# A change to a kernel

A Trainium2 kernel in Tile. Each change is traced through the code before it is run; then its result is given, and at the end why.

## The inputs

From the reference program:

~~~python
D_MODEL = 1024
BATCH = 1
SEQ = 512
DEPTH = 2
N_CONV_LAYERS = DEPTH // 2
N_ATTN_LAYERS = DEPTH - N_CONV_LAYERS
CONV_WIDTH = 3
HEAD_DIM = 64
N_HEADS = D_MODEL // HEAD_DIM
BRANCHES = ((128, 1), (512, 4), (2048, 16))
N_BRANCHES = len(BRANCHES)
Q_WIDTH = N_BRANCHES * N_HEADS * HEAD_DIM
D_FF = -(-8 * D_MODEL // (3 * 256)) * 256
ROPE_THETA = 10000.0
RMS_EPS = 1e-6
NEG_INF = -1e30
kernel_name = "yoco_shortconv_dilated_attention_trunk"
_drawn_inputs = setup_inputs
def setup_inputs(seed: int = 0) -> dict:
    key = jax.random.key(seed)
    ks = jax.random.split(key, 20)
    f32 = jnp.float32
    def w(k, shape, fan_in):
        return jax.random.normal(k, shape, f32) * (fan_in ** -0.5)
    def gain(k, shape):
        return 1.0 + 0.05 * jax.random.normal(k, shape, f32)
    x = jax.random.normal(ks[0], (BATCH, SEQ, D_MODEL), f32)
    offset = jax.random.randint(ks[1], (BATCH, 1), 0, 4096, dtype=jnp.int32)
    positions = offset + jnp.arange(SEQ, dtype=jnp.int32)[None, :]
    nA, nB = N_CONV_LAYERS, N_ATTN_LAYERS
    return {
        "x": x,
        "positions": positions,
        "mix_norm_pre": gain(ks[2], (DEPTH, D_MODEL)),
        "mix_norm_post": gain(ks[3], (DEPTH, D_MODEL)),
        "ffn_norm_pre": gain(ks[4], (DEPTH, D_MODEL)),
        "ffn_norm_post": gain(ks[5], (DEPTH, D_MODEL)),
        "ffn_w_gate_up": w(ks[6], (DEPTH, D_MODEL, 2 * D_FF), D_MODEL),
        "ffn_w_down": w(ks[7], (DEPTH, D_FF, D_MODEL), D_FF),
        "conv_w_in": w(ks[8], (nA, D_MODEL, 3 * D_MODEL), D_MODEL),
        "conv_w": w(ks[9], (nA, CONV_WIDTH, D_MODEL), CONV_WIDTH),
        "conv_w_out": w(ks[10], (nA, D_MODEL, D_MODEL), D_MODEL),
        "kv_norm": gain(ks[11], (D_MODEL,)),
        "w_kv": w(ks[12], (D_MODEL, 2 * Q_WIDTH), D_MODEL),
        "w_q": w(ks[13], (nB, D_MODEL, Q_WIDTH), D_MODEL),
        "w_o": w(ks[14], (nB, N_HEADS * HEAD_DIM, D_MODEL), N_HEADS * HEAD_DIM),
    }
def setup_inputs(seed=0):
    import zlib
    import numpy as np
    out = dict(_drawn_inputs(seed))
    spreads = {}
    factors = {}
    for name, (base, spread) in spreads.items():
        noise = np.random.default_rng([zlib.crc32(name.encode()), seed]).standard_normal(out[name].shape)
        drawn = base * np.exp(spread * noise) if base else spread * noise
        out[name] = __import__('jax').numpy.asarray(drawn.astype(out[name].dtype))
    for name, factor in factors.items():
        out[name] = (out[name] * factor).astype(out[name].dtype)
    return out
~~~

## The kernel

This version passes the check below.

~~~python
from contextlib import ExitStack, contextmanager, nullcontext
import concourse.bass as bass
import concourse.tile as tile
from concourse import mybir
from concourse._compat import with_exitstack
F32 = mybir.dt.float32
F32R = mybir.dt.float32r
BF16 = mybir.dt.bfloat16
I32 = mybir.dt.int32
U32 = mybir.dt.uint32
AF = mybir.ActivationFunctionType
ALU = mybir.AluOpType
P = 128
T = 512
NT = T // P
D = 1024
KT = D // P
DFF = 2816
NF = DFF // P
HD = 64
NH = 16
NB = 3
QW = NB * NH * HD
NG = 4
EPS = 1e-6
LINE = 256
MAGIC = 12582912.0
RS = (27.0 / 1024.0) ** (1.0 / 15.0)
PI_IN = 3.1415925
TWO_PI = (6.28125, 0.0019350051879882812, 3.0199159819573507e-07)
@with_exitstack
def trunk(
    ctx: ExitStack,
    tc: tile.TileContext,
    x: bass.AP,
    positions: bass.AP,
    mix_norm_pre: bass.AP,
    mix_norm_post: bass.AP,
    ffn_norm_pre: bass.AP,
    ffn_norm_post: bass.AP,
    ffn_w_gate_up: bass.AP,
    ffn_w_down: bass.AP,
    conv_w_in: bass.AP,
    conv_w: bass.AP,
    conv_w_out: bass.AP,
    kv_norm: bass.AP,
    w_kv: bass.AP,
    w_q: bass.AP,
    w_o: bass.AP,
    consts: bass.AP,
    out: bass.AP,
):
    nc = tc.nc
    PSUM = bass.MemoryType.PSUM
    keep = ctx.enter_context(tc.tile_pool(name="keep", bufs=1))
    wp = ctx.enter_context(tc.tile_pool(name="wp", bufs=2))
    dram = ctx.enter_context(tc.tile_pool(name="dram", bufs=2, space=bass.MemoryType.DRAM))
    psum = ctx.enter_context(tc.tile_pool(name="psum", bufs=4, space=PSUM))
    xp = [keep.tile([P, KT * T], F32R, name=n, align_bytes=LINE) for n in ("xh", "xl")]
    xh, xl = (t.rearrange("p (t k n) -> p t k n", t=NT, n=P) for t in xp)
    zh, zl = (t.rearrange("p (k r j) -> p k r j", k=KT, r=4) for t in xp)
    TJ = P // 4
    h = keep.tile([P, NT, D], F32, name="h")
    ident = keep.tile([P, P], F32, name="ident")
    cst = keep.tile([P, 576], F32, name="cst")
    invf, sgn = cst[:, 0:1], cst[:, 1:2]
    maskA, maskB = cst[:, 2:258], cst[:, 258:514]
    cos = keep.tile([P, T], F32, name="cos")
    sin = keep.tile([P, T], F32, name="sin")
    cols = keep.tile([P, 64], F32, name="cols")
    taps, gq, gkv = cols[:, 0:24], cols[:, 24:32], cols[:, 32:40]
    mhalf = keep.tile([P, 1], F32, name="mhalf")
    nc.vector.memset(mhalf, -0.5)
    def bank(tag, name):
        return psum.tile([P, T], F32, tag=tag, name=name)
    def split(hi, lo, src):
        return [nc.scalar.copy(hi, src).ins,
                nc.vector.tensor_tensor(lo, src, hi.bitcast(F32), ALU.subtract).ins]
    latest = []
    def load(src, a, b):
        raw = wp.tile([P, a, b], F32, tag="raw", name="raw")
        latest[:] = [nc.sync.dma_start(raw, src).ins]
        return raw
    def parts(src, gain=None, pool=wp, bufs=6):
        _, a, b = src.shape
        wh = pool.tile([P, a, b], F32R, tag="wh", name="wh", bufs=bufs, align_bytes=LINE)
        wl = pool.tile([P, a, b], F32R, tag="wl", name="wl", bufs=bufs, align_bytes=LINE)
        if gain is None:
            split(wh, wl, src)
            return wh, wl
        for i in range(a):
            g = gain[:, i:i + 1]
            nc.scalar.mul(wh[:, i], src[:, i], g)
            nc.vector.scalar_tensor_tensor(
                wl[:, i], src[:, i], g, wh[:, i].bitcast(F32), ALU.mult, ALU.subtract)
        return wh, wl
    def gained(raw, gain):
        return [parts(raw[:, k:k + 4], gain[:, k:k + 4]) for k in (0, 4)]
    def load_cols(w, c0):
        return load(w[:, c0:c0 + 256].rearrange("(k p) n -> p k n", p=P), KT, 256)
    traced = []
    def strict(op, *args, **kwargs):
        with tc.issue_after(traced[0]) if traced else nullcontext():
            traced[:] = [op(*args, **kwargs).ins]
    def feature_mm(jobs, t0, t1, attn, fill=None):
        outs = []
        for ps, _ in jobs:
            if attn:
                ps = ps.rearrange("p (r j) -> p r j", r=4)[:, :, t0 * TJ:t1 * TJ]
            else:
                ps = ps[:, t0 * P:t1 * P].rearrange("p (t n) -> p t n", n=P)
            outs.append(ps)
        x = [z[:, :, :, t0 * TJ:t1 * TJ] for z in (zh, zl)] if attn else [
            z[:, t0:t1].rearrange("p t k n -> p k t n") for z in (xh, xl)]
        todo = [(k, p) for k in range(KT) for p in range(3)]
        if t1 - t0 < NT:
            todo.sort(key=lambda kp: kp[1])
        for i, (k, p) in enumerate(todo):
            if fill and i == len(todo) // 2:
                fill()
            for ps, (_, w) in zip(outs, jobs):
                args = ps, w(p == 1, k), x[p == 2][:, k]
                kwargs = {"start": i == 0, "stop": i == len(todo) - 1}
                if fill:
                    strict(nc.tensor.matmul, *args, **kwargs)
                else:
                    nc.tensor.matmul(*args, **kwargs)
    @contextmanager
    def behind(marks):
        with ExitStack() as stack:
            for m in marks:
                stack.enter_context(tc.issue_after(m))
            yield
    def feature_mms(makers, between=None, attn=False, marks=((),) * 4, fill=None):
        half = NT // 2
        if between is None:
            pairs = [m() for m in makers]
            for i in range(0, len(pairs), 2):
                feature_mm(pairs[i:i + 2], 0, NT, attn, fill)
            return [ps for ps, _ in pairs]
        pairs = []
        for i in range(len(makers)):
            if i % 2 == 0:
                for m, mark in zip(makers[i:i + 2], marks[i:i + 2]):
                    with behind(mark):
                        pairs.append(m())
            feature_mm([pairs[i]], 0, half, attn)
            for f in between[i]:
                f()
        for i in range(0, len(pairs), 2):
            feature_mm(pairs[i:i + 2], half, NT, attn)
        return [ps for ps, _ in pairs]
    def makers(tag, raw, gain=None):
        ws = []
        def make(j):
            cs = slice(j * P, (j + 1) * P)
            ps = bank(tag, tag + "f")
            if gain is None:
                w = parts(raw[:, :, cs])
                return ps, lambda low, k: w[low][:, k, :]
            if not ws:
                ws.extend(gained(raw, gain))
            return ps, lambda low, k: ws[k // 4][low][:, k % 4, cs]
        return [lambda j=j: make(j) for j in range(2)]
    def token_mm(outs, ah, al, wh, wl, first, last, strictly=False):
        if strictly:
            for i, o in enumerate(outs):
                strict(nc.tensor.matmul, o, ah, wh[i], start=first, stop=False)
                strict(nc.tensor.matmul, o, ah, wl[i], start=False, stop=False)
                strict(nc.tensor.matmul, o, al, wh[i], start=False, stop=last)
            return
        for i, o in enumerate(outs):
            nc.tensor.matmul(o, ah, wh[i], start=first, stop=False)
        for i, o in enumerate(outs):
            nc.tensor.matmul(o, ah, wl[i], start=False, stop=False)
        for i, o in enumerate(outs):
            mm = nc.tensor.matmul(o, al, wh[i], start=False, stop=last)
        return mm.ins
    HALF = [slice(0, 512), slice(512, 1024)]
    def square(pool, y, ssq, junk=None):
        if junk is not None:
            return nc.vector.tensor_tensor_reduce(
                junk, y, y, 1.0 / 1024.0, 0.0, ALU.mult, ALU.add, ssq).ins
        junk = pool.tile([P, 512], BF16, tag="junk", name="junk")
        return nc.scalar.activation(
            junk, y, AF.Square, scale=1.0 / 32.0, accum_out=ssq).ins
    def rsqrt_mean(pool, ssq, tag):
        a = pool.tile([P, 1], F32, tag=tag + "a", name="a")
        nc.gpsimd.tensor_scalar(a, ssq[:, 0:1], EPS, ssq[:, 1:2], ALU.add, ALU.add)
        y = pool.tile([P, 1], F32, tag=tag + "y", name="y")
        nc.gpsimd.tensor_tensor(y, a, mhalf, ALU.pow)
        return y
    def row_gain(pool, g):
        t = pool.tile([P, D], F32, tag="grow", name="grow")
        with tc.issue_after(latest[0]):
            nc.sync.dma_start(t, g.partition_broadcast(P))
        return t
    def norm_x(pool, tt, gain, junk=(None, None), marks=None):
        ssq = pool.tile([P, 2], F32, tag="ssx", name="ssx")
        for i, c in enumerate(HALF):
            square(pool, h[:, tt, c], ssq[:, i:i + 1], junk[i])
        hn = pool.tile([P, D], F32, tag="hg", name="hn", bufs=3)
        r = rsqrt_mean(pool, ssq, "x")
        for i, c in enumerate(HALF):
            if gain is None:
                mark = nc.vector.tensor_scalar(hn[:, c], h[:, tt, c], r, None, ALU.mult)
            else:
                g = gain[i] if isinstance(gain, list) else gain[:, c]
                mark = nc.vector.scalar_tensor_tensor(
                    hn[:, c], h[:, tt, c], r, g, ALU.mult, ALU.mult)
        if marks is not None:
            marks[:] = [mark.ins]
        return hn
    def to_x(tt, hn, attn=False):
        for i, c in enumerate(HALF):
            ps = bank(("mm", "at")[i], "tr").rearrange("p (k t) -> p k t", t=P)
            for k in range(4):
                nc.tensor.transpose(ps[:, k, :], hn[:, c][:, k * P:(k + 1) * P], ident)
            ks = slice(4 * i, 4 * i + 4)
            if attn:
                js = slice(tt * TJ, tt * TJ + TJ)
                ps = ps.rearrange("p k (j r) -> p k r j", r=4)
                split(zh[:, ks, :, js], zl[:, ks, :, js], ps)
            else:
                marks = split(xh[:, tt, ks, :], xl[:, tt, ks, :], ps)
        return None if attn else marks
    class Next:
        def __init__(self, pool, ys, gpost, gpre, n=0):
            self.pool, self.ys, self.n = pool, ys, n
            self.gpost, self.gpre = (g if g is None else row_gain(pool, g) for g in (gpost, gpre))
            self.hn, self.ssq, self.yg = {}, {}, {}
            self.marks, self.added, self.normed = {}, {}, {}
        def add(self, tt, n):
            y, c = self.ys[tt][n], HALF[n]
            if n == 0:
                self.ssq[tt] = self.pool.tile([P, 2], F32, tag="ssn", name="ssn")
                self.yg[tt] = self.pool.tile([P, D], F32, tag="hg", name="yg", bufs=3)
            yg = self.yg[tt]
            marks = [square(self.pool, y, self.ssq[tt][:, n:n + 1]),
                     nc.vector.tensor_tensor(yg[:, c], y, self.gpost[:, c], ALU.mult).ins]
            if n == 1:
                self.marks[tt] = marks
                r = rsqrt_mean(self.pool, self.ssq[tt], "n")
                for c in HALF:
                    self.added[tt] = nc.vector.scalar_tensor_tensor(
                        h[:, tt, c], yg[:, c], r, h[:, tt, c], ALU.mult, ALU.add).ins
        def norm(self, tt):
            self.hn[tt] = norm_x(self.pool, tt, self.gpre, marks=self.normed.setdefault(tt, []))
        def x(self, tt):
            to_x(tt, self.hn.pop(tt), self.gpre is None)
        def after_half(self, tt, n):
            self.add(tt, n)
            if n == 1:
                self.norm(tt)
            if tt >= 2 and n == self.n:
                self.x(tt - 2)
        def rest(self):
            return {"between": [[], [lambda: self.x(2)], [], [lambda: self.x(3)]],
                    "marks": [self.marks[0]] * 2 + [[self.added[NT - 1]], self.normed[NT - 1]]}
    ahead = []
    def in_turn():
        return tc.issue_after(ahead[0]) if ahead else nullcontext()
    def down(apool, act, w, held_pool, after):
        nk = len(act)
        ys = [[bank("mm", f"y{tt}a"), bank("at", f"y{tt}b")] for tt in range(NT)]
        tail = 6
        held = []
        after = after(ys)
        def step(k, tt, a, w, ns=(0, 1)):
            ts = slice(tt * P, (tt + 1) * P)
            wh, wl = w
            return token_mm(
                [ys[tt][n] for n in ns], a[0][:, ts], a[1][:, ts],
                [wh[:, 0, HALF[n]] for n in ns], [wl[:, 0, HALF[n]] for n in ns],
                k == 0, k == nk - 1)
        for k in range(nk):
            if k % 2 == 0:
                raw = load(w[k * P:(k + 2) * P, :].rearrange("(j p) n -> p j n", p=P), 2, D)
            if k == nk - tail:
                hp = held_pool()
            if nk - tail <= k < nk - 4:
                pool, wk = hp, parts(raw[:, k % 2:k % 2 + 1, :], None, hp, tail - 4)
            else:
                pool, wk = apool, parts(raw[:, k % 2:k % 2 + 1, :])
            bufs = tail - 4 if pool is not apool else 4
            ah = pool.tile([P, T], F32R, tag="ah", name="ah", bufs=bufs, align_bytes=LINE)
            al = pool.tile([P, T], F32R, tag="al", name="al", bufs=bufs, align_bytes=LINE)
            split(ah, al, act[k])
            if k < nk - tail:
                for tt in range(NT):
                    step(k, tt, (ah, al), wk)
            else:
                held.append((k, (ah, al), wk))
        for tt in range(NT):
            for n in range(2):
                with in_turn():
                    for k, a, wk in held:
                        mark = step(k, tt, a, wk, (n,))
                    ahead[:] = [mark]
                with in_turn():
                    after.after_half(tt, n)
        return after
    def ffn(layer, pending, after):
        w = ffn_w_gate_up[layer]
        with ExitStack() as phase:
            apool = phase.enter_context(tc.tile_pool(name=f"a{layer}", bufs=4))
            act = []
            for n, bufs in ((1, NF - 12), (0, 12)):
                actp = tc.tile_pool(name=f"act{layer}{n}", bufs=1)
                stack = phase.enter_context(ExitStack())
                pool = stack.enter_context(actp)
                act = [pool.tile([P, T], F32, tag=f"act{k}", name="act")
                       for k in range(bufs)] + act
            for c in range(NF // 2):
                rg = load_cols(w, c * 256)
                ru = load_cols(w, DFF + c * 256)
                mg, mu = makers("mm", rg), makers("at", ru)
                ps = feature_mms(
                    [mg[0], mu[0], mg[1], mu[1]], **(pending.rest() if c == 0 else {}))
                for j in range(2):
                    s = apool.tile([P, T], F32, tag="silu", name="s", bufs=2)
                    nc.scalar.activation(s, ps[2 * j], AF.Silu)
                    nc.vector.tensor_tensor(act[2 * c + j], ps[2 * j + 1], s, ALU.mult)
            def held_pool():
                stack.close()
                return stack.enter_context(tc.tile_pool(name=f"held{layer}", bufs=2))
            return down(apool, act, ffn_w_down[layer], held_pool, after)
    def norm_pool(stack, n):
        return stack.enter_context(tc.tile_pool(name=f"norm{n}", bufs=2, side="right"))
    norm0 = ctx.enter_context(ExitStack())
    with ExitStack() as phase:
        npool = norm_pool(norm0, 0)
        apool = phase.enter_context(tc.tile_pool(name="ac", bufs=4))
        cp = phase.enter_context(tc.tile_pool(name="conv", bufs=1))
        act = [cp.tile([P, T], F32, name=f"conv{k}") for k in range(KT)]
        stack = phase.enter_context(ExitStack())
        up = stack.enter_context(tc.tile_pool(name="u", bufs=1))
        us = [up.tile([P, T + 2], F32, name=f"u{k}") for k in range(4)]
        angles = [up.tile([P, T], F32, name=f"angle{k}") for k in range(4)]
        w = conv_w_in[0]
        first = []
        g0 = npool.tile([1, D], F32, tag="grow", name="g0")
        ones = up.tile([1, P], F32, name="ones")
        rows = up.tile([40, P], F32, name="rows")
        nc.vector.memset(ones, 1.0)
        nc.scalar.dma_start(g0, mix_norm_pre[0:1, :])
        nc.scalar.dma_start(ident, consts[:, 0:P])
        for tt in range(NT):
            nc.sync.dma_start(h[:, tt, :], x[0, tt * P:(tt + 1) * P, :])
            if tt == 1:
                raw = wp.tile([P, KT, 256], F32, tag="raw", name="raw")
                for j in range(2):
                    cs = slice(j * P, (j + 1) * P)
                    latest[:] = [nc.sync.dma_start(
                        raw[:, :, cs], w[:, D:][:, cs].rearrange("(k p) n -> p k n", p=P)).ins]
                first.append(raw)
        nc.sync.dma_start(rows[0:24, :], conv_w[0].rearrange("j (c p) -> (j c) p", p=P))
        nc.sync.dma_start(rows[24:32, :], mix_norm_pre[1].rearrange("(c p) -> c p", p=P))
        nc.sync.dma_start(rows[32:40, :], kv_norm.rearrange("(c p) -> c p", p=P))
        zeros = up.tile([P, T], BF16, name="zeros")
        junk = up.tile([P, T], BF16, name="junk")
        nc.vector.memset(zeros, 0.0)
        idle = bank("at", "idle")
        def warm(n):
            for _ in range(n):
                mark = nc.tensor.matmul(idle, zeros[:, 0:P], zeros, start=True, stop=True).ins
            return mark
        with tc.issue_after(warm(4)):
            gain0 = [bank("mm", "g0a"), bank("at", "g0b")]
            for g, c in zip(gain0, HALF):
                mark = nc.tensor.matmul(g, ones, g0[:, c], start=True, stop=True).ins
        with tc.issue_after(mark):
            mark = warm(2)
        hn0 = [norm_x(npool, tt, gain0, (None, junk)) for tt in range(2)]
        with tc.issue_after(mark):
            for tt in range(2):
                marks0 = to_x(tt, hn0[tt])
        def x0(tt):
            with behind(marks0):
                hn = norm_x(npool, tt, gain0)
            to_x(tt, hn)
        for c in range(KT // 2):
            rc = first.pop() if first else load_cols(w, D + c * 256)
            rv = load_cols(w, 2 * D + c * 256)
            *pc, pv0, pv1 = feature_mms(
                makers("mm", rc) + makers("at", rv),
                [[], [lambda: x0(2)], [lambda: x0(3)], []] if c == 0 else None,
                marks=[()] + [marks0] * 3)
            pv = pv0, pv1
            if c == 0:
                ps = bank("mm", "colps")
                nc.tensor.transpose(ps[:, 0:40], rows, ident[0:40, 0:40])
                nc.vector.tensor_copy(cols[:, 0:40], ps[:, 0:40])
                for u in us:
                    nc.vector.memset(u[:, 0:2], 0.0)
            rb = load_cols(w, c * 256)
            pb = feature_mms(makers("at", rb))
            for j in range(2):
                k = 2 * c + j
                u = us[k % 4]
                cs = apool.tile([P, T], F32, tag="silu", name="cs", bufs=2)
                nc.scalar.copy(cs, pc[j])
                nc.vector.tensor_tensor(u[:, 2:T + 2], pv[j], cs, ALU.mult)
                acc = act[k]
                nc.vector.tensor_scalar(acc, u[:, 0:T], taps[:, k:k + 1], None, ALU.mult)
                for s in (1, 2):
                    nc.vector.scalar_tensor_tensor(
                        acc, u[:, s:s + T], taps[:, 8 * s + k:8 * s + k + 1], acc,
                        ALU.mult, ALU.add)
                mark = nc.vector.tensor_tensor(acc, pb[j], acc, ALU.mult)
            if c == 0:
                posi = angles[0].bitcast(I32)
                with tc.issue_after(latest[0]):
                    nc.sync.dma_start(cst[:, 0:514], consts[:, P:])
                    nc.sync.dma_start(posi, positions[0].partition_broadcast(P))
                ang, n, r = angles[1:4]
                with tc.issue_after(mark.ins):
                    nc.vector.tensor_copy(
                        n.rearrange("p (r j) -> p r j", r=4),
                        posi.rearrange("p (j r) -> p r j", r=4))
                    nc.vector.tensor_scalar(ang, n, invf, None, ALU.mult)
                    for dst, turn in ((sin, 0.0), (cos, 0.25)):
                        nc.vector.tensor_scalar(
                            n, ang, 0.15915494309189535, turn, ALU.mult, ALU.add)
                        nc.vector.tensor_scalar(n, n, MAGIC, -MAGIC, ALU.add, ALU.add)
                        nc.vector.scalar_tensor_tensor(r, n, -TWO_PI[0], ang, ALU.mult, ALU.add)
                        nc.vector.scalar_tensor_tensor(r, n, -TWO_PI[1], r, ALU.mult, ALU.add)
                        nc.vector.scalar_tensor_tensor(r, n, -TWO_PI[2], r, ALU.mult, ALU.add)
                        if turn:
                            nc.vector.tensor_scalar(r, r, 1.5707963267948966, None, ALU.add)
                        nc.vector.tensor_scalar(r, r, -PI_IN, PI_IN, ALU.max, ALU.min)
                        nc.scalar.activation(dst, r, AF.Sin)
                    nc.vector.tensor_scalar(sin, sin, sgn, None, ALU.mult)
        stack.close()
        pending = down(
            apool, act, conv_w_out[0],
            lambda: phase.enter_context(tc.tile_pool(name="heldc", bufs=2)),
            lambda ys: Next(npool, ys, mix_norm_post[0], ffn_norm_pre[0]))
    pending = ffn(0, pending, lambda ys: Next(npool, ys, ffn_norm_post[0], None))
    ys = [[None, None] for _ in range(NT)]
    ws = []
    def load_wo(n, *where):
        for c in range(2):
            raw = load(w_o[0][c * 512:(c + 1) * 512, HALF[n]].rearrange(
                "(j p) n -> p j n", p=P), 4, 512)
            for j in range(2):
                ws.append(parts(raw[:, 2 * j:2 * j + 2, :], None, *where))
    def wo_step(k, tt, n, strictly=False):
        wh, wl = ws[4 * n + k // 2]
        return token_mm([ys[tt][n]], xh[:, tt, k, :], xl[:, tt, k, :], [wh[:, k % 2, :]],
                        [wl[:, k % 2, :]], k == 0, k == KT - 1, strictly)
    with ExitStack() as inner:
        qkp = inner.enter_context(tc.tile_pool(name="qk", bufs=12))
        tp = inner.enter_context(tc.tile_pool(name="t", bufs=4))
        sp = inner.enter_context(tc.tile_pool(name="s", bufs=1))
        op = inner.enter_context(tc.tile_pool(name="o", bufs=1))
        vp = inner.enter_context(tc.tile_pool(name="v", bufs=1))
        pp = None
        O = op.tile([P, 6, T], F32, name="O")
        def rope(ps, name, g):
            dst = qkp.tile([P, T], F32, tag="qk", name=name)
            sw = tp.tile([P, T], F32, tag="t", name="sw")
            to = "p (b r j) -> p r b j" if g == 0 else "p (r b j) -> p r b j"
            d, w = (z.rearrange(to, r=4, b=NT) for z in (dst, sw))
            y, co, si = (z.rearrange("p (r b j) -> p r b j", r=4, b=NT) for z in (ps, cos, sin))
            for s in range(0, P, 64):
                nc.scalar.copy(w[s:s + 32], y[s + 32:s + 64])
                nc.scalar.copy(w[s + 32:s + 64], y[s:s + 32])
            nc.vector.tensor_tensor(d, y, co, ALU.mult)
            nc.vector.tensor_tensor(w, w, si, ALU.mult)
            nc.vector.tensor_tensor(dst, dst, sw, ALU.add)
            return dst
        def rope_mms(g, i, rest, fill):
            c0 = g * NH * HD + i * 256
            d = []
            ms = []
            for src, gain in ((w_q[0], gq), (w_kv, gkv)):
                tag = "at" if ms and rest else "mm"
                ms += makers(tag, load_cols(src, c0), gain)
                if not rest:
                    d += [rope(ps, f"qk{g}", g) for ps in feature_mms(
                        ms[-2:], None, True, fill=fill)]
                    fill()
            if rest:
                d = [rope(ps, f"qk{g}", g) for ps in feature_mms(ms, attn=True, **rest)]
            return d[0:2], d[2:4]
        def cols0(b):
            return (0, 128) if b == 0 else (256 * b - 128, 256)
        class Heads:
            def __init__(self, i, qk):
                self.i, self.qk = i, qk
                self.pt = [pp.tile([P, 4, (896, 1024)[part]], F32, tag=f"p{part}", name=f"p{part}")
                           for part in range(2)]
                self.st = [sp.tile([P, NT, 4, 2], F32, tag=f"st{part}", name=f"st{part}")
                           for part in range(2)]
                self.vs, self.fs, self.flight, self.o = [], [], [], {}
            def p(self, part, hh, b):
                lo, n = cols0(b) if part == 0 else (256 * b, 256)
                return self.pt[part][:, hh, lo:lo + n]
            def scores(self, part, pr):
                st = self.st[part]
                banks = [[bank("at", "s").rearrange("p (b k) -> p b k", b=2) for _ in range(2)]
                         for _ in range(2)]
                for b in range(NT):
                    for e in range(2):
                        if part == 0 and b + e == 0:
                            continue
                        q, k = self.qk[e + 1 if part else 0]
                        kb = b if part else b - 1 + e
                        for h2 in range(2):
                            rw = slice(64 * h2, 64 * h2 + 64)
                            strict(nc.tensor.matmul,
                                   banks[b // 2][h2][:, b % 2, e * P:(e + 1) * P],
                                   q[pr][rw, b * P:(b + 1) * P], k[pr][rw, kb * P:(kb + 1) * P],
                                   start=True, stop=True)
                for b in range(NT):
                    lo = 128 if part == 0 and b == 0 else 0
                    mask = (maskA, maskB)[part]
                    for h2 in range(2):
                        hh = 2 * pr + h2
                        nc.vector.tensor_tensor_reduce(
                            self.p(part, hh, b), banks[b // 2][h2][:, b % 2, lo:], mask[:, lo:],
                            1.0, -3.0e38, ALU.add, ALU.max, st[:, b, hh, 0:1])
                for hh in (2 * pr, 2 * pr + 1):
                    nm = sp.tile([P, NT], F32, tag="nm", name="nm", bufs=4)
                    nc.vector.tensor_scalar(nm, st[:, :, hh, 0], -0.125, None, ALU.mult)
                    for b in range(NT):
                        p = self.p(part, hh, b)
                        nc.scalar.activation(p, p, AF.Exp, bias=nm[:, b:b + 1], scale=0.125,
                                             accum_out=st[:, b, hh, 1:2])
            def factors(self):
                other = []
                flat = [st.rearrange("p b h x -> p b (h x)") for st in self.st]
                ots = [sp.tile([P, NT, 4, 2], F32, tag=f"ot{n}", name=f"ot{n}") for n in range(2)]
                oflat = [o.rearrange("p b h x -> p b (h x)") for o in ots]
                bounce = [dram.tile([T, 8], F32, tag=f"d{n}", name=f"d{n}") for n in range(2)]
                tiles = [d.rearrange("(r b j) x -> r j b x", r=4, b=NT) for d in bounce]
                rows = [d.rearrange("(r p) x -> p r x", p=P) for d in bounce]
                for r in range(4):
                    nc.gpsimd.dma_start(tiles[0][r], flat[0][r * TJ:(r + 1) * TJ])
                nc.gpsimd.dma_start(rows[1], flat[1])
                for r in range(4):
                    nc.gpsimd.dma_start(oflat[0][r * TJ:(r + 1) * TJ], tiles[1][r])
                nc.gpsimd.dma_start(oflat[1], rows[0])
                for part in range(2):
                    a, b = self.st[part], ots[part]
                    ma, la, mb, lb = a[:, :, :, 0], a[:, :, :, 1], b[:, :, :, 0], b[:, :, :, 1]
                    mx = sp.tile([P, NT, 4], F32, tag="mx", name="mx", bufs=2)
                    ea = sp.tile([P, NT, 4], F32, tag="ea", name="ea", bufs=2)
                    eb = sp.tile([P, NT, 4], F32, tag="eb", name="eb", bufs=2)
                    f = sp.tile([P, NT, 4], F32, tag=f"f{part}", name=f"f{part}", bufs=2)
                    nc.vector.tensor_tensor(mx, ma, mb, ALU.max)
                    nc.vector.tensor_tensor(ea, ma, mx, ALU.subtract)
                    nc.vector.tensor_tensor(eb, mb, mx, ALU.subtract)
                    nc.scalar.activation(ea, ea, AF.Exp, scale=0.125)
                    nc.scalar.activation(eb, eb, AF.Exp, scale=0.125)
                    nc.vector.tensor_tensor(f, ea, la, ALU.mult)
                    nc.vector.tensor_tensor(eb, eb, lb, ALU.mult)
                    nc.vector.tensor_tensor(f, f, eb, ALU.add)
                    nc.vector.reciprocal(f, f)
                    nc.vector.tensor_tensor(f, f, ea, ALU.mult)
                    self.fs.append(f)
            def values(self, g):
                raw = load_cols(w_kv, QW + g * NH * HD + self.i * 256)
                w = gained(raw, gkv)
                v = vp.tile([P, NT, 256], F32, tag=f"v{g}", name=f"v{g}")
                self.vs.append(v)
                ps = [bank("mm", "vps").rearrange("p (b k) -> p b k", b=2) for _ in range(2)]
                def piece(n):
                    for k in range(KT):
                        wh, wl = (x[:, k % 4, :] for x in w[k // 4])
                        for p in range(3):
                            for m in range(2):
                                strict(nc.tensor.matmul,
                                       ps[m][:, n, :], (zh, zh, zl)[p][:, k, 2 * m + n],
                                       (wh, wl, wh)[p],
                                       start=k == 0 and p == 0, stop=k == KT - 1 and p == 2)
                    if n:
                        for m in range(2):
                            rs = slice(2 * m, 2 * m + 2)
                            if g:
                                nc.scalar.copy(v[:, rs, :], ps[m])
                                continue
                            for r in (2 * m, 2 * m + 1):
                                for b in range(NT):
                                    nc.scalar.copy(
                                        v[r * TJ:(r + 1) * TJ, b, :],
                                        ps[m][b * TJ:(b + 1) * TJ, r - 2 * m, :])
                return [lambda: piece(0), lambda: piece(1)]
            def transposed(self, pr, part, hh, b2):
                trf = bank("at", "tr")
                tr = trf.rearrange("p (b k) -> p b k", b=2)
                trs = tp.tile([P, 2, 256], F32, tag="t", name="trs")
                lo0 = 128 if part == 0 and b2 == 0 else 0
                for b in (b2, b2 + 1):
                    lo = 128 if part == 0 and b == 0 else 0
                    p = self.p(part, hh, b)
                    nc.vector.tensor_scalar(
                        p, p, self.fs[part][:, b, hh:hh + 1], None, ALU.mult)
                    for e in range(lo, 256, P):
                        strict(nc.tensor.transpose,
                               tr[:, b - b2, e:e + P], p[:, e - lo:e - lo + P], ident)
                nc.scalar.copy(trs.rearrange("p a b -> p (a b)")[:, lo0:], trf[:, lo0:])
                return trs
            def times_v(self, pr, part, b2, trs):
                new = pr not in self.o
                if new:
                    self.o[pr] = bank("at", "o")
                o = self.o[pr]
                for b in (b2, b2 + 1):
                    for e in range(2):
                        if part == 0 and b + e == 0:
                            continue
                        for hh in range(2):
                            orow = slice(64 * hh, 64 * hh + 64)
                            vcol = slice(128 * pr + 64 * hh, 128 * pr + 64 * hh + 64)
                            v = self.vs[1 + e][:, b, vcol] if part else self.vs[0][:, b - 1 + e, vcol]
                            out = o[orow].rearrange("p (r j) -> p r j", r=4)
                            rhs = trs[hh][:, b - b2, e * P:(e + 1) * P]
                            if part == 0:
                                out = out[:, :, b * TJ:(b + 1) * TJ]
                                rhs = rhs.rearrange("p (r j) -> p r j", r=4)
                            else:
                                out = out[:, b]
                            first = new and b == 0 and e == 0
                            strict(nc.tensor.matmul, out, v, rhs, start=first,
                                   stop=part == 0 and e == 1, skip_group_check=True)
                if part == 1 or b2 == 0:
                    return
                k = 2 * self.i + pr
                if k < 6:
                    nc.scalar.copy(O[:, k, :], o)
                else:
                    heads_x(k, o)
            def units(self):
                def unit(n, what):
                    if n % 2 == 0:
                        self.rest()
                    if what:
                        pr, part, b2 = what
                        self.flight.append((what, [
                            self.transposed(pr, part, hh, b2) for hh in (2 * pr, 2 * pr + 1)]))
                whats = [(pr, part, b2) for pr in range(2) for part in (1, 0) for b2 in (0, 2)]
                return [lambda a=a: unit(*a) for a in enumerate(whats + [None])]
            def rest(self):
                for what, trs in self.flight:
                    self.times_v(*what, trs)
                self.flight.clear()
        def heads_x(k, o):
            split(xh[:, :, k, :].rearrange("p t (j r) -> p t j r", r=4),
                  xl[:, :, k, :].rearrange("p t (j r) -> p t j r", r=4),
                  o.rearrange("p (r t j) -> p t j r", r=4, t=NT))
        todo = []
        def fill():
            if todo:
                todo.pop(0)()
        for i in range(NG):
            qk = [rope_mms(g, i, pending.rest() if i == 0 and g == 0 else {}, fill)
                  for g in range(NB)]
            while todo:
                fill()
            if pp is None:
                norm0.close()
                pp = inner.enter_context(tc.tile_pool(name="p", bufs=1))
            heads = Heads(i, qk)
            todo += [lambda a=(part, pr): heads.scores(*a)
                     for part in range(2) for pr in range(2)]
            for g in range(NB):
                for piece in heads.values(g):
                    fill()
                    piece()
            heads.factors()
            todo += [lambda: None] * (3 if i < NG - 1 else 0) + heads.units()
        load_wo(0)
        for k in range(6):
            heads_x(k, O[:, k, :])
        for tt in range(NT):
            ys[tt][0] = bank("mm", f"y{tt}")
        steps = [(k, tt) for k in range(6) for tt in range(NT)]
        for n, f in enumerate(list(todo)):
            for s in steps[3 * n:3 * n + 3]:
                wo_step(*s, 0, True)
            f()
    with ExitStack() as phase:
        npool = norm_pool(phase, 1)
        wo = phase.enter_context(ExitStack())
        wop = wo.enter_context(tc.tile_pool(name="wo", bufs=4))
        pending = Next(npool, ys, mix_norm_post[1], ffn_norm_pre[1], 1)
        load_wo(1, wop, 4)
        for tt in range(NT):
            ys[tt][1] = bank("at", f"y{tt}")
        tail = 7, 0
        for n in range(2):
            for k in range((6, 0)[n], tail[n]):
                for tt in range(NT):
                    wo_step(k, tt, n)
        for tt in range(NT):
            for n in range(2):
                with in_turn():
                    for k in range(tail[n], KT):
                        mark = wo_step(k, tt, n)
                    ahead[:] = [mark]
                with in_turn():
                    pending.after_half(tt, n)
        wo.close()
        class Last(Next):
            def after_half(self, tt, n):
                self.add(tt, n)
                if n == 1:
                    for q, c in zip((nc.sync, nc.scalar if tt == NT - 1 else nc.sync), HALF):
                        q.dma_start(out[0, tt * P:(tt + 1) * P, c], h[:, tt, c])
        ffn(1, pending, lambda ys: Last(npool, ys, ffn_norm_post[1], None))
_INS = ["x", "positions", "mix_norm_pre", "mix_norm_post", "ffn_norm_pre", "ffn_norm_post",
        "ffn_w_gate_up", "ffn_w_down", "conv_w_in", "conv_w", "conv_w_out", "kv_norm",
        "w_kv", "w_q", "w_o"]
def _consts():
    import numpy as np
    neg = np.float32(-1e30)
    p = np.arange(P)
    c = np.zeros((P, 130 + 512), np.float32)
    c[:, 0:128] = np.eye(P, dtype=np.float32)
    half = HD // 2
    c[:, 128] = (10000.0 ** (-(np.arange(half, dtype=np.float32)) / np.float32(half))).astype(np.float32)[p % half]
    c[:, 129] = np.where(p % HD < half, -1.0, 1.0)
    q, k = p[:, None], p[None, :]
    tq, tk = (4 * (z % 32) + z // 32 for z in (q, k))
    c[:, 130:258] = np.where(tk >= tq, 0, neg)
    c[:, 258:386] = np.where(tk <= tq, 0, neg)
    c[:, 386:514] = np.where(k <= q, 0, neg)
    c[:, 514:642] = np.where((k <= q) & (k % 4 == q % 4), 0, neg)
    return c
def kernel(**inputs):
    import numpy as np
    import concourse.bacc as bacc
    from concourse.bass_utils import run_bass_kernel_spmd
    nc = bacc.Bacc("TRN2", target_bir_lowering=False, num_devices=1)
    arrays, args = {}, []
    given = {n: np.ascontiguousarray(inputs[n]) for n in _INS}
    given["consts"] = _consts()
    for name, a in given.items():
        arrays[f"in_{name}"] = a
        args.append(nc.dram_tensor(f"in_{name}", a.shape, mybir.dt.from_np(a.dtype), kind="ExternalInput").ap())
    args.append(nc.dram_tensor("out_0", (1, T, D), F32, kind="ExternalOutput").ap())
    with tile.TileContext(nc, schedule_with_timeline_sim=True) as tc:
        trunk(tc, *args)
    r = run_bass_kernel_spmd(nc, [arrays], core_ids=[0])
    return r.results[0]["out_0"]
~~~

## The check

Each version is built for the chip and then run in the instruction-level simulator with its race detector on. The run must end, and the outputs must be finite and agree with the reference within bounds. A version can fail by a data race, a semaphore race, a deadlock, NaN or inf, wrong values, a read of memory that it has not written, or a refusal by the build. The simulator fills memory that was never written with NaN and refuses most reads of bytes that still belong to an earlier tile. Tile gives a tile its slot at its first write; tiles of one tag take their slots in the order in which the code first writes them, while other ready work may be reordered; a deadlock over slots is found when the kernel is built.

## Change 1, to the kernel above

~~~diff
--- before.py
+++ after.py
@@ -134,7 +134,10 @@
     def feature_mms(makers, between=None, attn=False, marks=((),) * 4, fill=None):
         half = NT // 2
         if between is None:
-            pairs = [m() for m in makers]
+            pairs = []
+            for m, mark in zip(makers, marks):
+                with behind(mark):
+                    pairs.append(m())
             for i in range(0, len(pairs), 2):
                 feature_mm(pairs[i:i + 2], 0, NT, attn, fill)
             return [ps for ps, _ in pairs]
@@ -150,12 +153,17 @@
         for i in range(0, len(pairs), 2):
             feature_mm(pairs[i:i + 2], half, NT, attn)
         return [ps for ps, _ in pairs]
-    def makers(tag, raw, gain=None):
+    def makers(tag, raw, gain=None, fused=True):
         ws = []
         def make(j):
             cs = slice(j * P, (j + 1) * P)
             ps = bank(tag, tag + "f")
-            if gain is None:
+            if gain is not None and not fused:
+                for k in range(0, KT, 4):
+                    g = gain[:, k:k + 4].rearrange("p (a x) -> p a x", x=1)
+                    nc.vector.tensor_tensor(raw[:, k:k + 4, cs], raw[:, k:k + 4, cs],
+                                            g.broadcast_to([P, 4, P]), ALU.mult)
+            if gain is None or not fused:
                 w = parts(raw[:, :, cs])
                 return ps, lambda low, k: w[low][:, k, :]
             if not ws:
@@ -220,16 +228,18 @@
             if attn:
                 js = slice(tt * TJ, tt * TJ + TJ)
                 ps = ps.rearrange("p k (j r) -> p k r j", r=4)
-                split(zh[:, ks, :, js], zl[:, ks, :, js], ps)
+                marks = split(zh[:, ks, :, js], zl[:, ks, :, js], ps)
             else:
                 marks = split(xh[:, tt, ks, :], xl[:, tt, ks, :], ps)
-        return None if attn else marks
+        return marks
     class Next:
         def __init__(self, pool, ys, gpost, gpre, n=0):
             self.pool, self.ys, self.n = pool, ys, n
             self.gpost, self.gpre = (g if g is None else row_gain(pool, g) for g in (gpost, gpre))
             self.hn, self.ssq, self.yg = {}, {}, {}
-            self.marks, self.added, self.normed = {}, {}, {}
+            self.marks, self.added, self.normed, self.made = {}, {}, {}, {}
+        def pieces(self, tt):
+            return HALF
         def add(self, tt, n):
             y, c = self.ys[tt][n], HALF[n]
             if n == 0:
@@ -241,13 +251,13 @@
             if n == 1:
                 self.marks[tt] = marks
                 r = rsqrt_mean(self.pool, self.ssq[tt], "n")
-                for c in HALF:
+                for c in self.pieces(tt):
                     self.added[tt] = nc.vector.scalar_tensor_tensor(
                         h[:, tt, c], yg[:, c], r, h[:, tt, c], ALU.mult, ALU.add).ins
         def norm(self, tt):
             self.hn[tt] = norm_x(self.pool, tt, self.gpre, marks=self.normed.setdefault(tt, []))
         def x(self, tt):
-            to_x(tt, self.hn.pop(tt), self.gpre is None)
+            self.made[tt] = to_x(tt, self.hn.pop(tt), self.gpre is None)
         def after_half(self, tt, n):
             self.add(tt, n)
             if n == 1:
@@ -315,8 +325,10 @@
                 rg = load_cols(w, c * 256)
                 ru = load_cols(w, DFF + c * 256)
                 mg, mu = makers("mm", rg), makers("at", ru)
-                ps = feature_mms(
-                    [mg[0], mu[0], mg[1], mu[1]], **(pending.rest() if c == 0 else {}))
+                rest = pending.rest() if c == 0 else {}
+                if c == 1:
+                    rest["marks"] = [pending.made[NT - 1]] * 4
+                ps = feature_mms([mg[0], mu[0], mg[1], mu[1]], **rest)
                 for j in range(2):
                     s = apool.tile([P, T], F32, tag="silu", name="s", bufs=2)
                     nc.scalar.activation(s, ps[2 * j], AF.Silu)
@@ -365,7 +377,7 @@
             for _ in range(n):
                 mark = nc.tensor.matmul(idle, zeros[:, 0:P], zeros, start=True, stop=True).ins
             return mark
-        with tc.issue_after(warm(4)):
+        with tc.issue_after(warm(9)):
             gain0 = [bank("mm", "g0a"), bank("at", "g0b")]
             for g, c in zip(gain0, HALF):
                 mark = nc.tensor.matmul(g, ones, g0[:, c], start=True, stop=True).ins
@@ -445,18 +457,28 @@
                 "(j p) n -> p j n", p=P), 4, 512)
             for j in range(2):
                 ws.append(parts(raw[:, 2 * j:2 * j + 2, :], None, *where))
+    op = ctx.enter_context(ExitStack())
+    O = op.enter_context(tc.tile_pool(name="o", bufs=1)).tile(
+        [P, 6, T], F32, name="O", align_bytes=LINE)
+    def heads_of(k):
+        if k < 6:
+            return xh[:, :, k, :], xl[:, :, k, :]
+        return (O[:, 2 * (k - 6) + i, :].bitcast(F32R).rearrange("p (t n) -> p t n", n=P)
+                for i in range(2))
+    def heads_x(k, o):
+        split(*(x.rearrange("p t (j r) -> p t j r", r=4) for x in heads_of(k)),
+              o.rearrange("p (r t j) -> p t j r", r=4, t=NT))
     def wo_step(k, tt, n, strictly=False):
         wh, wl = ws[4 * n + k // 2]
-        return token_mm([ys[tt][n]], xh[:, tt, k, :], xl[:, tt, k, :], [wh[:, k % 2, :]],
+        ah, al = heads_of(k)
+        return token_mm([ys[tt][n]], ah[:, tt], al[:, tt], [wh[:, k % 2, :]],
                         [wl[:, k % 2, :]], k == 0, k == KT - 1, strictly)
     with ExitStack() as inner:
         qkp = inner.enter_context(tc.tile_pool(name="qk", bufs=12))
         tp = inner.enter_context(tc.tile_pool(name="t", bufs=4))
         sp = inner.enter_context(tc.tile_pool(name="s", bufs=1))
-        op = inner.enter_context(tc.tile_pool(name="o", bufs=1))
         vp = inner.enter_context(tc.tile_pool(name="v", bufs=1))
         pp = None
-        O = op.tile([P, 6, T], F32, name="O")
         def rope(ps, name, g):
             dst = qkp.tile([P, T], F32, tag="qk", name=name)
             sw = tp.tile([P, T], F32, tag="t", name="sw")
@@ -476,10 +498,11 @@
             ms = []
             for src, gain in ((w_q[0], gq), (w_kv, gkv)):
                 tag = "at" if ms and rest else "mm"
-                ms += makers(tag, load_cols(src, c0), gain)
+                ms += makers(tag, load_cols(src, c0), gain, not rest)
                 if not rest:
+                    marks = [pending.made[NT - 1] if i == 0 and g == 1 else ()] * 2
                     d += [rope(ps, f"qk{g}", g) for ps in feature_mms(
-                        ms[-2:], None, True, fill=fill)]
+                        ms[-2:], None, True, marks, fill)]
                     fill()
             if rest:
                 d = [rope(ps, f"qk{g}", g) for ps in feature_mms(ms, attn=True, **rest)]
@@ -646,10 +669,6 @@
                 for what, trs in self.flight:
                     self.times_v(*what, trs)
                 self.flight.clear()
-        def heads_x(k, o):
-            split(xh[:, :, k, :].rearrange("p t (j r) -> p t j r", r=4),
-                  xl[:, :, k, :].rearrange("p t (j r) -> p t j r", r=4),
-                  o.rearrange("p (r t j) -> p t j r", r=4, t=NT))
         todo = []
         def fill():
             if todo:
@@ -676,10 +695,11 @@
             heads_x(k, O[:, k, :])
         for tt in range(NT):
             ys[tt][0] = bank("mm", f"y{tt}")
-        steps = [(k, tt) for k in range(6) for tt in range(NT)]
-        for n, f in enumerate(list(todo)):
-            for s in steps[3 * n:3 * n + 3]:
-                wo_step(*s, 0, True)
+        steps = [(k, tt) for ks in (range(2), range(2, 6)) for t0 in (0, 2) for k in ks
+                 for tt in (t0, t0 + 1)]
+        for n, f in zip((4, 3, 2, 2, 2, 2, 2, 1, 6), list(todo)):
+            for _ in range(n):
+                wo_step(*steps.pop(0), 0, True)
             f()
     with ExitStack() as phase:
         npool = norm_pool(phase, 1)
@@ -689,25 +709,26 @@
         load_wo(1, wop, 4)
         for tt in range(NT):
             ys[tt][1] = bank("at", f"y{tt}")
-        tail = 7, 0
-        for n in range(2):
-            for k in range((6, 0)[n], tail[n]):
-                for tt in range(NT):
-                    wo_step(k, tt, n)
         for tt in range(NT):
-            for n in range(2):
+            wo_step(6, tt, 0)
+        for n, k0 in enumerate((7, 0)):
+            for tt in range(NT):
                 with in_turn():
-                    for k in range(tail[n], KT):
+                    for k in range(k0, KT):
                         mark = wo_step(k, tt, n)
                     ahead[:] = [mark]
                 with in_turn():
                     pending.after_half(tt, n)
         wo.close()
+        op.close()
         class Last(Next):
+            def pieces(self, tt):
+                return HALF if tt < NT - 1 else [HALF[0], slice(512, 768), slice(768, 1024)]
             def after_half(self, tt, n):
                 self.add(tt, n)
                 if n == 1:
-                    for q, c in zip((nc.sync, nc.scalar if tt == NT - 1 else nc.sync), HALF):
+                    for q, c in zip((nc.sync, nc.scalar if tt == NT - 1 else nc.sync, nc.sync),
+                                    self.pieces(tt)):
                         q.dma_start(out[0, tt * P:(tt + 1) * P, c], h[:, tt, c])
         ffn(1, pending, lambda ys: Last(npool, ys, ffn_norm_post[1], None))
 _INS = ["x", "positions", "mix_norm_pre", "mix_norm_post", "ffn_norm_pre", "ffn_norm_post",
~~~

### Trace

1. Hunks in order.
- `feature_mms`, no-`between` path: makers now run under `behind(mark)`, zipped with `marks`.
- `makers`: new `fused=False` path scales `raw` in place by `gain`, then `parts(raw[:, :, cs])` (tags wh/wl, bufs 6).
- `to_x` always returns marks; `Next` gains `made` and `pieces`.
- `ffn`: c == 1 gets marks from `pending.made[3]`.
- `warm(9)`: more matmuls into `idle`.
- Pool "o" moves out of `inner`; `heads_of(k)` puts the hi/lo parts of heads 6, 7 into `O[:, 0:4]` through `bitcast(F32R)`.
- `rope_mms`: unfused for i = 0, g = 0; marks for g = 1.
- `wo_step` order in the drain loop and in the tail; `op.close()` after `wo.close()`.
- `Last.pieces`: three pieces and three stores for tt = 3.

2. Does `zip(makers, marks)` drop a maker? The default `marks` has 4 entries for at most 4 makers. `ffn` c = 1 passes 4 for 4; `rope_mms` passes 2 for `ms[-2:]`. `made[3]` is set by `self.x(3)` inside `rest()["between"]`, traced at c = 0 or at i = 0, g = 0, before use. The edges point to earlier-traced instructions, so they close no cycle among themselves.

3. Unfused path. `raw[:, k:k+4, cs]` is [128, 4, 128]; `g` is `gq` or `gkv` columns broadcast to [128, 4, 128]. Both inputs are SBUF from partition 0. j = 0 and j = 1 scale disjoint column halves, so each element is scaled once. Row k·128+p takes `gain[p, k]`, matching `gained`. `cols` was written at conv c = 0. Four `parts` calls give four wh and four wl tiles of 8·128·4 = 4096 bytes, live through both halves, within bufs 6. The product is rounded once before the split, at most an fp32-level difference.

4. Pool nesting. Left order is keep, wp, o, then qk, t, s, v, p. `inner` closes, then `wo` opens above "o"; `wo.close()` precedes `op.close()`, so closing is in stack order. `O` is 6·512·4 = 12288 bytes in both versions. In the tail it adds to "wo" (8 tiles × 4 KiB), after the much larger attention pools are gone. `ffn(1)` opens after both close.

5. Who writes and reads `O[:, 0:4]`? For i = 0..2, `nc.scalar.copy(O[:, k, :], o)` fills k = 0..5. After the loop `heads_x(k, O[:, k, :])` for k = 0..5 reads them into `xh`/`xl`. The remaining `todo` holds the 9 units of i = 3 (8 `whats` plus `None`). `rest()` runs on even n: unit 4 flushes (0,0,0), (0,0,2), giving `heads_x(6, o)` into `O[:, 0]`, `O[:, 1]`; unit 8 gives k = 7 into `O[:, 2]`, `O[:, 3]`. These writes are traced after the reads of the same tile, so Tile orders them. `wo_step(6, ...)` and `wo_step(7, ...)` are traced after both. The view "p (t n)" with "(j r)" matches `xh[:, :, k, :]`, and the offsets are multiples of 2048 bytes.

6. Dtype of the new operands. `O` is declared F32 and has F32 writers (`nc.scalar.copy(O[:, k, :], o)`), yet bytes of it become the stationary float32r operand. The last writers of those bytes, in `split`, write through the F32R view. Whether the build objects to a tile with both kinds of writer, the Trainium skill does not say; the printed lines show only that the bytes read were last written as F32R. This stays open as a risk.

7. Drain loop. Counts 4+3+2+2+2+2+2+1+6 = 24 = len(steps), and zip meets 9 units. Order: k 0,1 for tt 0,1; k 0,1 for tt 2,3; k 2..5 for tt 0,1; k 2..5 for tt 2,3. For each tt, k = 0 comes first with `start`, each in its own "mm" bank. `load_wo(0)` takes four wh and four wl tiles of six slots, so all `ws[0..3]` can be live and the new order needs no slot freed. The four "mm" banks are freed from `vps` before, and units use only "at".

8. Tail, n = 0 pass. `wo_step(6, tt, 0)` for all tt, then k = 7 per tt and `after_half(tt, 0)`. `add(tt, 0)` allocates `ssq` with tag "ssn" (pool bufs 2) and `yg` with tag "hg" (bufs 3). In the passing order each tt ran n = 0 then n = 1, so these tiles freed per tt. Now all four n = 0 calls are traced first. Can the slots free?
- ssn0, ssn1 take both slots at the ScalarE `square` of tt = 0, 1. ssn2 needs ssn0 released, which needs the square of (0, n=1) and the GpSimd read in `rsqrt_mean`.
- yg0, yg1, yg2 take all three "hg" slots. yg3 needs one released.

9. The ssn chain. The square (0, 1) needs the matmuls into `ys[0][1]`. `in_turn` edges hold only on the engine of `ahead[0]`, TensorE, so those matmuls wait for the k = 7 steps and not for ScalarE squares. The square (0, 1) also first-writes a "junk" tile (bufs 2). Junk tiles are written in code order: junk for (2, 0) precedes junk for (0, 1). The instruction that writes junk (2, 0) is the same activation whose `accum_out` first-writes ssn2, which waits for ssn0. ssn0 is released only after the square (0, 1), whose junk tile comes after junk (2, 0) in tag order. That is a cycle.

10. The "hg" chain. Code order of first writes: yg0, yg1, yg2, yg3, then hn0 in `norm(0)`. yg0 is released after `nc.vector.tensor_tensor(yg[:, c], ...)` of (0, 1) and the adds into `h`, which need `r` from ssn0, which needs the square (0, 1) blocked in step 9. So yg3 is stuck as well. Setting step 9 aside, yg0 would free for yg3, yg1 for hn0, yg2 for hn1, yg3 for hn2; hn3 needs hn0, freed by `x(0)`. `x(0)` in `after_half(2, 1)` takes an "mm" bank, free after the n = 0 reads, and the fourth "at" bank, since `ys[3][1]` is first written after it. This chain alone resolves; the block comes from step 9.

11. Test of the cycle once more. `square(self.pool, y, self.ssq[tt][:, n:n + 1])` has `junk=None`, so each call makes `pool.tile([P, 512], BF16, tag="junk")`. Trace order: (0,0), (1,0), (2,0), (3,0), (0,1). `norm_pool` has `bufs=2`, and "ssn" gives no override. ssn0 and ssn1 each hold an unwritten column 1 until their n = 1 squares, fifth and later in the junk order. The third junk writer cannot issue without an ssn slot. No line breaks the cycle.

12. `Last.pieces`. For tt = 3 the adds and stores cover 0:512, 512:768, 768:1024; the zip has three queues. For tt < 3 it stops at two. `down` keeps the per-tt n order, so no slot problem arises there. `warm(9)` only repeats start/stop matmuls into one bank.

13. Weighing. The slot cycle of steps 9 and 11 follows from tag order and buffer counts, on every schedule, and slot deadlocks are found at build. The mixed F32/F32R use of `O` in step 6 is only a possible refusal and rests on unknown builder behaviour. The forecast is a deadlock over the "ssn" and "junk" slots in the reordered tail.

Verdict before the run: it deadlocks (chance of passing: 10 in 100).

### Result

The version deadlocked.

~~~text
DeadlockException: Deadlock detected!
Tile ssn_9593 (needed by I-9596, InstActivation from kernel.py::193) is waiting for a slot of tag 'ssn' (without tag= or offset=, a tile's tag is its name) of pool 'norm1' (bufs=2); all of that tag's slots are held by ssn_9577, ssn_9585.
Tile raw_10097 (needed by I-10098, InstDMACopy from kernel.py::82) is waiting for a slot of tag 'raw' (without tag= or offset=, a tile's tag is its name) of pool 'wp' (bufs=2); all of that tag's slots are held by raw_9847, raw_9849.
If the tiles on a line above must be live at the same time, raise bufs= for their tag or give some of them another tag.
  line 765, in kernel: with tile.TileContext(nc, schedule_with_timeline_sim=True) as tc:
~~~

## Trying a fix

Steps 9 and 11 found it: ssn_9593 is the tile of (2, 0), ssn_9577 and ssn_9585 those of (0, 0) and (1, 0) in norm1. The n-outer tail keeps four sums open, so "ssn" needs NT slots; the raw_10097 line is likely downstream.

~~~diff
--- before.py
+++ after.py
@@ -244,5 +244,5 @@
             y, c = self.ys[tt][n], HALF[n]
             if n == 0:
-                self.ssq[tt] = self.pool.tile([P, 2], F32, tag="ssn", name="ssn")
+                self.ssq[tt] = self.pool.tile([P, 2], F32, tag="ssn", name="ssn", bufs=NT)
                 self.yg[tt] = self.pool.tile([P, D], F32, tag="hg", name="yg", bufs=3)
             yg = self.yg[tt]
~~~

All four n = 0 squares get slots, so the square of (0, 1) can run. Tag "hg" still has three slots, but yg of tile 0 frees for tile 3, and the later tiles follow as in step 10. Two more padded 32-byte slots cost 64 bytes per partition. The F32/F32R use of O stays the main risk. Chance of passing: 84 in 100.

The patched version was refused by the build.

~~~text
DOES NOT COMPILE: [INTERNAL_ERROR] [NCC_INLA001] Unhandled exception with message: === BIR verification failed ===
Reason: Instruction output is consumed by FP32r matmult I-9562 but is not rounded to FP32r
Instruction: I-5683
Opcode: TensorCopy
Instruction Source: (TensorCopy: I-5683)Source Kernel "kernel:"File "kernel.py",line 655
Output index: 0
Argument AP:
Access Pattern: [[3072,128],[1,512]]
Offset: 0
Memory Location: {O_3972}@SB<0,139520>(128x12288)#Internal DebugInfo: <O_3972||[128, 6, 512]>
[cut]
~~~

### A second try, on top of the first

The run shows the first fault gone: the slots are found and the build reaches its verifier, where the risk of step 6 shows. I-5683 writes 512 elements at offset 0 of the F32 tile O_3972, which is k = 0 of `nc.scalar.copy(O[:, k, :], o)`; I-9562, likely a `wo_step` of head 6, reads that location as FP32r. The later F32R writes of `split` do not clear the early one. The change set this off with `O[...].bitcast(F32R)` in `heads_of`. Rounding the copies would lose the low parts of heads 0 to 5. Heads 6 and 7 need a location written only as F32R: a second tile of the same one-slot tag, whose 8192 bytes fit in O's 12288. A tile beside O would overfill the attention phase. The message is cut after the memory location.

~~~diff
--- before.py
+++ after.py
@@ -459,10 +459,11 @@
                 ws.append(parts(raw[:, 2 * j:2 * j + 2, :], None, *where))
     op = ctx.enter_context(ExitStack())
-    O = op.enter_context(tc.tile_pool(name="o", bufs=1)).tile(
-        [P, 6, T], F32, name="O", align_bytes=LINE)
+    opool = op.enter_context(tc.tile_pool(name="o", bufs=1))
+    O = opool.tile([P, 6, T], F32, tag="o", name="O", align_bytes=LINE)
+    O67 = opool.tile([P, 4, T], F32R, tag="o", name="O67", align_bytes=LINE)
     def heads_of(k):
         if k < 6:
             return xh[:, :, k, :], xl[:, :, k, :]
-        return (O[:, 2 * (k - 6) + i, :].bitcast(F32R).rearrange("p (t n) -> p t n", n=P)
+        return (O67[:, 2 * (k - 6) + i, :].rearrange("p (t n) -> p t n", n=P)
                 for i in range(2))
     def heads_x(k, o):
~~~

O is now written and read as F32 only, and O67 only written through F32R views and read by float32r matmuls, like xh and xl. O67 is first written in unit 4 of the last group, after the six `heads_x(k, O[:, k, :])` calls are traced, so O's slot frees without a cycle. Space is unchanged. Risks are a verifier that matches by address across tiles, and a further refusal behind the cut. Chance of passing: 85 in 100.

The patched version passed the check.

The second try passed: the check accepts the four "ssn" slots together with O67. The patch cures both faults for the check; it was not run on a chip. In the refused version `split` had already written the bytes of blocks 6 and 7 through the F32R view before the matmuls read them, so O67 changes which tile they belong to and what the verifier finds, not their values. It keeps the new tail order. `O67` shares O's one slot, so its first write waits for all six `heads_x` calls that read O, where the view waited only for its own columns. That I-9562 belongs to head block 6 was a guess; no run tests it.

## Why change 1 failed

The first rule comes from the check's description: a tile gets its slot at its first write, and tiles of one tag are first written in code order. Before the change each tt ran n = 0 and then n = 1, so one unfinished "ssn" tile was followed by its own release. The message does not name the closing edge; tag "junk" remains the likely one.

The deadlock hid a second fault. The second rule comes from the verifier's message: an instruction whose output is consumed by an FP32r matmul must round that output to FP32r. A write that was overwritten before the matmul was still refused. Before the change `O` was read only as F32, and blocks 6 and 7 went to `xh` and `xl`, which are F32R tiles written by `split`. With the `bitcast(F32R)` view, the plain copies into `O` and the matmul operands shared one memory location.

On a chip. The build stops while the instructions are being ordered, so no program exists and nothing reaches a chip.

The trace in hindsight. Steps 9 and 11 decided it: two "ssn" slots, the third writer blocked, the releasing square fifth in "junk" order. The message confirms the "ssn" wait but names no junk edge. Step 10 holds where it lets the "hg" chain resolve alone: the patched version passed with three "hg" slots. Step 6 left the mixed use of `O` open as a risk, and step 13 weighed it as only a possible refusal. The run after the first try showed that it was a real refusal.

To carry over. When a change swaps the nesting of two loops around a helper that allocates a tile on one call and finishes it on a later call, count how many tiles of that tag are now open at once against `bufs`. Then check whether the releasing instruction first-writes another tag behind the instruction that is waiting. When a tile is reused through a float32r view as a matmul operand, look at every writer of that tile, earlier ones included.
